# A change to a kernel

A Trainium2 kernel in Tile. Each change is traced through the code before it is run; then its result is given, and at the end why.

## The inputs

From the reference program:

~~~python
D_MODEL = 2048
BATCH = 1
SEQ = 256
DEPTH = 1
CHUNK = 64
N_META = 16
LEAD = 128
Q_BLOCK = 128
EPS = 1e-6
CONV_DIM = 512
CONV_W = 3
ML_HEADS = 4
ML_DK = 256
ML_DV = 256
ML_DIM = ML_HEADS * ML_DV
DA_HEADS = 4
DA_HD = 64
DA_VD = 2 * DA_HD
DA_DIM = DA_HEADS * DA_VD
D_FF = 5632
FFN_CONV_W = 3
N_BRANCH = 3
D_IN = 3 * CONV_DIM + 2 * ML_HEADS * ML_DK + 2 * ML_DIM + 2 * ML_HEADS + 4 * DA_HEADS * DA_HD + DA_DIM + N_BRANCH * D_MODEL
kernel_name = "hybrid_gated_conv_mlstm_diffattn_encoder"
_drawn_inputs = setup_inputs
def setup_inputs(seed: int = 0) -> dict:
    key = jax.random.key(seed)
    ks = jax.random.split(key, 24)
    nrm = lambda k, shape, s: jax.random.normal(k, shape, jnp.float32) * s
    b_if = jnp.stack([nrm(ks[5], (DEPTH, ML_HEADS), 0.1),
                      jnp.linspace(3.0, 6.0, ML_HEADS)[None, :] + nrm(ks[6], (DEPTH, ML_HEADS), 0.1)], axis=1)
    return {
        "x": nrm(ks[0], (BATCH, SEQ, D_MODEL), 1.0),
        "meta": nrm(ks[1], (N_META, D_MODEL), 1.0),
        "norm_mix": 1.0 + nrm(ks[2], (DEPTH, D_MODEL), 0.02),
        "w_in": nrm(ks[3], (DEPTH, D_MODEL, D_IN), D_MODEL ** -0.5),
        "conv_a": nrm(ks[4], (DEPTH, CONV_W, CONV_DIM), CONV_W ** -0.5),
        "b_if": b_if,
        "ml_norm": 1.0 + nrm(ks[7], (DEPTH, ML_DIM), 0.02),
        "da_lambda": nrm(ks[8], (DEPTH, 4, DA_HD), 0.1),
        "da_norm": 1.0 + nrm(ks[9], (DEPTH, DA_VD), 0.02),
        "w_br_a": nrm(ks[10], (DEPTH, CONV_DIM, D_MODEL), CONV_DIM ** -0.5),
        "w_br_m": nrm(ks[11], (DEPTH, ML_DIM, D_MODEL), ML_DIM ** -0.5),
        "w_br_d": nrm(ks[12], (DEPTH, DA_DIM, D_MODEL), DA_DIM ** -0.5),
        "w_out": nrm(ks[13], (DEPTH, D_MODEL, D_MODEL), D_MODEL ** -0.5),
        "norm_ffn": 1.0 + nrm(ks[14], (DEPTH, D_MODEL), 0.02),
        "w_up": nrm(ks[15], (DEPTH, D_MODEL, 2 * D_FF), D_MODEL ** -0.5),
        "conv_ffn": nrm(ks[16], (DEPTH, FFN_CONV_W, D_FF), FFN_CONV_W ** -0.5),
        "conv_ffn_b": nrm(ks[17], (DEPTH, D_FF), 0.02),
        "w_down": nrm(ks[18], (DEPTH, D_FF, D_MODEL), D_FF ** -0.5),
        "norm_f": 1.0 + nrm(ks[19], (D_MODEL,), 0.02),
    }
def setup_inputs(seed=0):
    import zlib
    import numpy as np
    out = dict(_drawn_inputs(seed))
    spreads = {}
    factors = {'ml_norm': 8.0, 'da_norm': 6.512, 'norm_ffn': 4.143, 'conv_ffn_b': 6.173, 'norm_f': 2.916}
    for name, (base, spread) in spreads.items():
        noise = np.random.default_rng([zlib.crc32(name.encode()), seed]).standard_normal(out[name].shape)
        drawn = base * np.exp(spread * noise) if base else spread * noise
        out[name] = __import__('jax').numpy.asarray(drawn.astype(out[name].dtype))
    for name, factor in factors.items():
        out[name] = (out[name] * factor).astype(out[name].dtype)
    return out
~~~

## The kernel

This version passes the check below.

~~~python
from collections import deque
from contextlib import ExitStack
import numpy as np
import concourse.bass as bass
import concourse.tile as tile
from concourse import mybir
from concourse._compat import with_exitstack
F32 = mybir.dt.float32
F32R = mybir.dt.float32r
AF = mybir.ActivationFunctionType
ALU = mybir.AluOpType
PSUM = bass.MemoryType.PSUM
P = 128
DM = 2048
KT = DM // P
NMETA = 16
SEQ = 256
TOK = NMETA + SEQ
SKIP = NMETA - 2
TQ = TOK - SKIP
NH = 4
FF = 5632
FT = FF // P
FG = 2
FGT = FT // FG
EPS = 1e-6
NEG = -1.0e30
LAM_INIT = 0.2
BLK = 8
HOLD = 9
HEAD, HCH = 3, 4
KTILES = [(0, 16), (16, 128), (144, 128)]
QTILES = [(14, 2, 16), (16, 128, 144), (144, 128, 272)]
ORIGIN = [15, 79, 207]
C_AX, C_AB, C_AC, C_Q, C_K, C_V, C_O = 0, 4, 8, 12, 20, 28, 36
COL_IF = 5632
COL_D = COL_IF + 2 * NH
def _const_layout():
    off, o = {}, 0
    for name, n in (
        ("mlm0", 17), ("mlm1", 145), ("mlm2", 273),
        ("dam0", 16), ("dam1", 144), ("dam2", 272),
        ("nt0_0", 17), ("nt1_0", 145), ("nt1_1", 145),
        ("nt2_0", 273), ("nt2_1", 273), ("nt2_2", 273),
        ("sel", NH * 128),
    ):
        off[name] = (o, n)
        o += n
    return off, o
COFF, CW = _const_layout()
def _constants():
    c = np.zeros((P, CW), np.float32)
    def put(name, a):
        o, n = COFF[name]
        c[: a.shape[0], o : o + n] = a
    for i, (q0, nq, nk) in enumerate(QTILES):
        t = q0 + np.arange(nq)[:, None]
        s = np.arange(nk)[None, :]
        put(f"mlm{i}", np.concatenate([np.zeros((nq, 1)), np.where(s <= t, 0.0, NEG)], 1).astype(np.float32))
        cid = lambda a: np.where(a < NMETA, 0, 1 + (a - NMETA) // 64)
        put(f"dam{i}", np.where(cid(s) <= cid(t), 0.0, NEG).astype(np.float32))
        for k, (k0, n) in enumerate(KTILES):
            if k0 >= nk:
                continue
            tt = k0 + np.arange(n)[:, None]
            ss = np.arange(-1, nk)[None, :]
            a = (tt <= ORIGIN[i]).astype(np.float32) - (tt <= ss).astype(np.float32)
            put(f"nt{i}_{k}", a)
    sel = np.zeros((NH, NH, 128), np.float32)
    for h in range(NH):
        sel[h, h] = 1.0
    put("sel", sel.reshape(NH, -1))
    return c
VEC = {}
VW = 0
for _n, _w in (("g_mix", KT), ("g_ffn", KT), ("g_f", KT), ("conv_a", 12), ("ml_norm", 8), ("da_norm", 1),
               ("conv_f", 3 * FT), ("conv_fb", FT), ("b_if", 8), ("lam", 256)):
    VEC[_n] = (VW, _w)
    VW += _w
def _blocks():
    jobs = _jobs()
    out = []
    head, jobs = jobs[:HEAD], jobs[HEAD:]
    for k in range(0, KT, HCH):
        for (name, c0), _, _ in head:
            out += [(name, i, c0) for i in range(k, k + HCH)]
    for (name, c0), k0, K in jobs:
        out += [(name, i, c0) for i in range(k0, k0 + K)]
    return out
def _jobs():
    jobs = []
    base_d = [("w_in", COL_D + i * 128) for i in range(12)]
    w = lambda i: ("w_in", i * 128)
    ga = lambda b, ct: ("w_in", COL_D + 1536 + b * DM + ct * 128)
    for h in range(NH):
        for part in range(3):
            jobs.append((base_d[part * 4 + h], 0, KT))
    for i in range(4):
        for c in (C_AX, C_AC, C_AB):
            jobs.append((w(c + i), 0, KT))
    for ct in range(KT):
        jobs.append((ga(0, ct), 0, KT))
        jobs.append((("w_br_a", ct * 128), 0, 4))
    for h in range(NH):
        for c in (C_Q, C_K, C_V, C_O):
            for j in range(2):
                jobs.append((w(c + 2 * h + j), 0, KT))
    for ct in range(KT):
        jobs.append((ga(2, ct), 0, KT))
        jobs.append((("w_br_d", ct * 128), 0, 4))
    for ct in range(KT):
        jobs.append((ga(1, ct), 0, KT))
        jobs.append((("w_br_m", ct * 128), 0, 8))
    for ct in range(KT):
        jobs.append((("w_out", ct * 128), 0, KT))
    for g in range(FG):
        for f in range(g * FGT, (g + 1) * FGT):
            jobs.append((("w_up", f * 128), 0, KT))
            jobs.append((("w_up", FF + f * 128), 0, KT))
        for ct in range(KT):
            jobs.append((("w_down", ct * 128), g * FGT, FGT))
    return jobs
NSLAB = -(-len(_blocks()) // BLK)
class Stream:
    def __init__(self, nc, pools, src, tick, ahead, nraw):
        self.nc, self.src, self.tick = nc, src, tick
        self.praw, self.psplit = pools
        self.ahead, self.nraw = ahead, nraw
        self.raw, self.part, self.after_load = {}, {}, {}
        self.nload = self.nsplit = self.n = 0
    def load_to(self, i):
        while self.nload < min(i, NSLAB):
            t = self.praw.tile([P, BLK * P], F32, tag="raw", name="w_raw")
            self.nc.sync.dma_start(t, self.src[self.nload])
            if self.nload in self.after_load:
                self.after_load[self.nload]()
            self.raw[self.nload] = t
            self.nload += 1
    def split_to(self, i):
        while self.nsplit < min(i, NSLAB):
            s = self.nsplit
            self.load_to(s + 1)
            raw = self.raw.pop(s)
            hi = self.psplit.tile([P, BLK * P], F32R, tag="hi", name="w_hi")
            lo = self.psplit.tile([P, BLK * P], F32R, tag="lo", name="w_lo")
            self.nc.scalar.copy(hi, raw)
            self.nc.vector.tensor_tensor(lo, raw, hi.bitcast(F32), op=ALU.subtract)
            self.part[s] = (hi, lo)
            self.nsplit += 1
            self.load_to(s + 1 + self.nraw)
    def block(self):
        s, j = divmod(self.n, BLK)
        self.n += 1
        if j == 0:
            self.split_to(s + 1 + self.ahead)
            self.part.pop(s - 1, None)
            self.tick()
        hi, lo = self.part[s]
        return hi[:, j * P : (j + 1) * P], lo[:, j * P : (j + 1) * P]
@with_exitstack
def encoder_layer_kernel(ctx: ExitStack, tc, xT, wst, wif, vecs, eye, consts, outT):
    nc = tc.nc
    V, S, G, T = nc.vector, nc.scalar, nc.gpsimd, nc.tensor
    base = ctx.enter_context(tc.tile_pool(name="base", bufs=1))
    praw = ctx.enter_context(tc.tile_pool(name="praw", bufs=5))
    psplit = ctx.enter_context(tc.tile_pool(name="psplit", bufs=4))
    small = ctx.enter_context(tc.tile_pool(name="small", bufs=6))
    work = ctx.enter_context(tc.tile_pool(name="work", bufs=2))
    psum = ctx.enter_context(tc.tile_pool(name="psum", bufs=8, space=PSUM))
    def bank():
        return psum.tile([P, 512], F32, tag="ps", name="ps")
    vec = base.tile([P, VW], F32, name="vec")
    ident = base.tile([P, P], F32, name="ident")
    ones = base.tile([P, P], F32, name="ones")
    V.memset(ones, 1.0)
    nhalf = base.tile([P, 4], F32, name="nhalf")
    V.memset(nhalf, -0.5)
    warm = base.tile([P, 1], F32, name="warm")
    S.activation(warm, ones[:, 0:1], AF.Copy, scale=ones[:, 0:1])
    def vs(name, i=0, n=1):
        o = VEC[name][0] + i
        return vec[:, o : o + n]
    deferred = deque()
    background = deque()
    NACT = 2
    hold = [HOLD]
    def tick():
        hold[0] -= 1
        while deferred and hold[0] < 0:
            deferred.popleft()()
        if background and hold[0] < 0:
            gens = [background[i] for i in range(min(NACT, len(background)))]
            g = gens[0]
            background.remove(g)
            try:
                next(g)
            except StopIteration:
                return
            background.insert(min(NACT - 1, len(background)), g)
    done = set()
    def mark(key, g):
        yield from g
        done.add(key)
    def drain(key=None):
        while background if key is None else key not in done:
            tick()
    stream = Stream(nc, (praw, psplit), wst, tick, ahead=3, nraw=5)
    def mm3(o, xh, xl, k, c0, c1, start, stop):
        wh, wl = stream.block()
        T.matmul(o, wh, xh[:, k, c0:c1], start=start, stop=False)
        T.matmul(o, wh, xl[:, k, c0:c1], start=False, stop=False)
        T.matmul(o, wl, xh[:, k, c0:c1], start=False, stop=stop)
    def proj(K, xh, xl, ks, c0, c1, evac):
        ps = bank()
        o = ps[:, : c1 - c0]
        for i in range(K):
            mm3(o, xh, xl, ks + i, c0, c1, i == 0, i == K - 1)
        deferred.append(lambda: evac(o))
    def split(hi, lo, src):
        S.copy(hi, src)
        V.tensor_tensor(lo, src, hi.bitcast(F32), op=ALU.subtract)
    def split_scaled(hi, lo, src, g):
        S.activation(hi, src, AF.Copy, scale=g)
        V.scalar_tensor_tensor(lo, src, g, hi.bitcast(F32), op0=ALU.mult, op1=ALU.subtract)
    def rstd_cols(acc, cols, out):
        ps = bank()
        n = len(cols)
        for j, (a, m) in enumerate(cols):
            T.matmul(ps[:m, j : j + 1], acc[:, a : a + m], ones[:, 0:1], start=True, stop=True)
        ms = small.tile([P, 4], F32, tag="ms", name="ms")
        V.memset(ms, 1.0)
        for j, (a, m) in enumerate(cols):
            V.tensor_scalar(ms[:m, j : j + 1], ps[:m, j : j + 1], 1.0 / DM, EPS, op0=ALU.mult, op1=ALU.add)
        G.tensor_tensor(out[:, :n], ms[:, :n], nhalf[:, :n], op=ALU.pow)
    def rstd_rows(cols, r, out):
        ps = bank()
        n = 0
        for j, (a, m) in enumerate(cols):
            dg = small.tile([P, P], F32, tag="dg", name="dg", bufs=2)
            V.tensor_scalar(dg[:m, :m], ident[:m, :m], r[:m, j : j + 1], None, op0=ALU.mult)
            T.matmul(ps[:, a : a + m], ones[:m, :], dg[:m, :m], start=True, stop=True)
            n = max(n, a + m)
        V.tensor_copy(out, ps[:, :n])
    x_sb = base.tile([P, KT, TOK], F32, tag="acc", name="x_sb")
    uh = base.tile([P, KT, TOK], F32R, tag="uh", name="uh")
    ul = base.tile([P, KT, TOK], F32R, tag="ul", name="ul")
    mstack = ExitStack()
    mixl = ExitStack()
    ymp = mstack.enter_context(tc.tile_pool(name="ymp", bufs=1))
    mix = mixl.enter_context(tc.tile_pool(name="mix", bufs=1))
    mwork = mixl.enter_context(tc.tile_pool(name="mwork", bufs=2))
    cst = mix.tile([P, CW], F32, name="cst")
    sqa = ymp.tile([P, HCH, TOK], F32, tag="y0", name="sqa")
    sq = ymp.tile([P, HCH, TOK], F32, tag="y1", name="sq")
    R = base.tile([P, TOK], F32, name="R")
    rcol = base.tile([P, 4], F32, name="rcol")
    def load_rest():
        nc.sync.dma_start(vec[:, KT:], vecs[:, KT:])
        nc.sync.dma_start(ident, eye)
    stream.after_load[8] = load_rest
    stream.after_load[12] = lambda: nc.sync.dma_start(cst, consts)
    nc.sync.dma_start(vec[:, :KT], vecs[:, :KT])
    for c in range(0, KT, HCH):
        for d in ((0, 2), (2, 4)) if c == 0 else ((0, HCH),):
            nc.sync.dma_start(x_sb[:, c + d[0] : c + d[1], :], xT[:, c + d[0] : c + d[1], :])
        stream.load_to((c + HCH) * HEAD // BLK)
        for k in range(c, c + HCH):
            split_scaled(uh[:, k, :], ul[:, k, :], x_sb[:, k, :], vs("g_mix", k))
        stream.split_to((c + HCH) * HEAD // BLK)
        xc = x_sb[:, c : c + HCH, :]
        if c == 0:
            G.tensor_tensor(sqa, xc, xc, op=ALU.mult)
        else:
            G.tensor_tensor(sq, xc, xc, op=ALU.mult)
            G.tensor_tensor(sqa, sqa, sq, op=ALU.add)
    G.tensor_tensor(sqa[:, 0:2, :], sqa[:, 0:2, :], sqa[:, 2:4, :], op=ALU.add)
    G.tensor_tensor(sqa[:, 0, :], sqa[:, 0, :], sqa[:, 1, :], op=ALU.add)
    def rows_gen():
        rstd_cols(sqa[:, 0, :], KTILES, rcol)
        rstd_rows(KTILES, rcol, R)
    deferred.append(rows_gen)
    def cc(name, rows=P, a=0, n=None):
        o, w = COFF[name]
        return cst[:rows, o + a : o + (w if n is None else a + n)]
    lamp = small.tile([P, 64], F32, tag="lamp", name="lamp", bufs=2)
    lam2 = mix.tile([P, 2], F32, name="lam2")
    nlam = mix.tile([P, 1], F32, name="nlam")
    dn = mix.tile([P, 1], F32, name="dn")
    def lam_setup():
        for j in range(2):
            V.scalar_tensor_tensor(lamp, vs("lam", 128 * j, 64), 1.0, vs("lam", 128 * j + 64, 64),
                                   op0=ALU.mult, op1=ALU.mult, accum_out=lam2[:, j : j + 1])
        S.activation(lam2, lam2, AF.Exp)
        V.tensor_tensor(nlam, lam2[:, 1:2], lam2[:, 0:1], op=ALU.subtract)
        V.tensor_scalar(nlam, nlam, LAM_INIT, None, op0=ALU.subtract)
        V.tensor_scalar(dn, vs("da_norm"), 1.0 - LAM_INIT, None, op0=ALU.mult)
    dqk = ymp.tile([P, NH, TQ + TOK], F32, tag="y0", name="dqk")
    dva = ymp.tile([P, NH, 3, P], F32, tag="y1", name="dva")
    dq = [dqk[:, h, :TQ] for h in range(NH)]
    dk = [dqk[:, h, TQ:] for h in range(NH)]
    dv = [dva[:, h] for h in range(NH)]
    ydh = mix.tile([P, NH, TQ], F32R, name="ydh")
    ydl = mix.tile([P, NH, TQ], F32R, name="ydl")
    def evac_scaled(dst, c0, c1):
        return lambda ps: V.tensor_tensor(dst, ps, R[:, c0:c1], op=ALU.mult)
    def transpose_keys(src, nk, nq, tag):
        ps = bank()
        dst = mwork.tile([P, 3, P], F32, tag=tag, name=tag)
        n = 0
        for j, (k0, m) in enumerate(KTILES):
            if k0 < nk:
                T.transpose(ps[:m, j * P : j * P + nq], src[:nq, k0 : k0 + m], ident[:nq, :nq])
                n += 1
        v3 = ps[:, 0 : 3 * P].rearrange("p (j q) -> p j q", j=3)
        V.tensor_copy(dst[:16, 0, :nq], v3[:16, 0, :nq])
        if n > 1:
            S.copy(dst[:, 1:n, :nq], v3[:, 1:n, :nq])
        return dst, n
    def to_tokens(src, dst):
        ps = bank()
        for j, (k0, m) in enumerate(KTILES):
            T.transpose(ps[:m, j * P : (j + 1) * P], src[:, k0 : k0 + m], ident)
        v3 = ps[:, 0 : 3 * P].rearrange("p (j q) -> p j q", j=3)
        V.tensor_copy(dst[:16, 0, :], v3[:16, 0, :])
        S.copy(dst[:, 1:3, :], v3[:, 1:3, :])
    def v_evac(dst):
        def f(ps):
            vt = mwork.tile([P, TOK], F32, tag="vt", name="vt")
            V.tensor_tensor(vt, ps, R, op=ALU.mult)
            def g():
                to_tokens(vt, dst)
                return
                yield
            background.appendleft(g())
        return f
    def diff_gen(h, i):
        q0, nq, nk = QTILES[i]
        a = q0 - SKIP
        mx = small.tile([P, 2], F32, tag="mx", name="mx")
        rs = small.tile([P, 2], F32, tag="rs", name="rs")
        pm = []
        for m in range(2):
            ps = bank()
            r = slice(64 * m, 64 * m + 64)
            T.matmul(ps[:nq, :nk], dq[h][r, a : a + nq], dk[h][r, :nk], start=True, stop=True)
            p = mwork.tile([P, TOK], F32, tag=f"p{m}", name=f"p{m}")
            V.tensor_tensor_reduce(p[:nq, :nk], ps[:nq, :nk], cc(f"dam{i}", nq), 1.0, NEG,
                                   op0=ALU.add, op1=ALU.max, accum_out=mx[:nq, m : m + 1])
            pm.append(p)
        V.tensor_scalar(mx[:nq], mx[:nq], -0.125, None, op0=ALU.mult)
        for m in range(2):
            S.activation(pm[m][:nq, :nk], pm[m][:nq, :nk], AF.Exp, bias=mx[:nq, m : m + 1], scale=0.125,
                         accum_out=rs[:nq, m : m + 1])
        V.reciprocal(rs[:nq], rs[:nq])
        V.tensor_tensor(rs[:nq, 1:2], rs[:nq, 1:2], nlam[:nq], op=ALU.mult)
        V.tensor_scalar(pm[0][:nq, :nk], pm[0][:nq, :nk], rs[:nq, 0:1], None, op0=ALU.mult)
        V.scalar_tensor_tensor(pm[0][:nq, :nk], pm[1][:nq, :nk], rs[:nq, 1:2], pm[0][:nq, :nk],
                               op0=ALU.mult, op1=ALU.add)
        yield
        aT, n = transpose_keys(pm[0], nk, nq, "aT")
        yield
        ps = bank()
        for j in range(n):
            m = KTILES[j][1]
            T.matmul(ps[:nq, :P], aT[:m, j, :nq], dv[h][:m, j, :], start=(j == 0), stop=(j == n - 1))
        o = mwork.tile([P, P], F32, tag="hs", name="o")
        os_ = mwork.tile([P, P], F32, tag="hsq", name="os")
        ss = small.tile([P, 2], F32, tag="ss", name="ss")
        S.copy(o[:nq], ps[:nq, :P])
        S.activation(os_[:nq], o[:nq], AF.Square, accum_out=ss[:nq, 0:1])
        V.tensor_scalar(ss[:nq, 1:2], ss[:nq, 0:1], 1.0 / P, EPS, op0=ALU.mult, op1=ALU.add)
        G.tensor_tensor(ss[:nq, 0:1], ss[:nq, 1:2], nhalf[:nq, 0:1], op=ALU.pow)
        V.tensor_scalar(os_[:nq], o[:nq], ss[:nq, 0:1], None, op0=ALU.mult)
        yield
        ps = bank()
        T.transpose(ps[:, :nq], os_[:nq, :], ident[:nq, :nq])
        split_scaled(ydh[:, h, a : a + nq], ydl[:, h, a : a + nq], ps[:, :nq], dn)
    def head_jobs(jobs):
        ps = [bank() for _ in jobs]
        for k0 in range(0, KT, HCH):
            for p, (c0, c1, _) in zip(ps, jobs):
                for k in range(k0, k0 + HCH):
                    mm3(p[:, : c1 - c0], uh, ul, k, c0, c1, k == 0, k == KT - 1)
        for p, (c0, c1, evac) in zip(ps, jobs):
            deferred.append(lambda p=p, c0=c0, c1=c1, evac=evac: evac(p[:, : c1 - c0]))
    def job16(c0, c1, evac):
        proj(KT, uh, ul, 0, c0, c1, evac)
    deferred.append(lam_setup)
    for h in range(NH):
        first3 = ((SKIP, TOK, evac_scaled(dq[h], SKIP, TOK)), (0, TOK, evac_scaled(dk[h], 0, TOK)),
                  (0, TOK, v_evac(dv[h])))
        if h == 0:
            head_jobs(first3)
        else:
            for j in first3:
                job16(*j)
        for i in (2, 1, 0):
            background.append(mark(("d", h, i), diff_gen(h, i)))
    yah = mix.tile([P, 4, TQ], F32R, tag="m0", name="yah")
    yal = mix.tile([P, 4, TQ], F32R, tag="m1", name="yal")
    NA = TQ + 2
    A0 = SKIP - 2
    for i in range(4):
        ax = mwork.tile([P, NA], F32, tag="ax", name="ax")
        pa = mwork.tile([P, NA], F32, tag="pa", name="pa")
        ya = mwork.tile([P, TQ], F32, tag="ya", name="ya")
        job16(A0, TOK, evac_scaled(ax, A0, TOK))
        def ac(ps, ax=ax, pa=pa, ya=ya, i=i):
            V.tensor_tensor(pa, ps, R[:, A0:TOK], op=ALU.mult)
            V.tensor_tensor(pa, pa, ax, op=ALU.mult)
            V.tensor_scalar(ya, pa[:, 0:TQ], vs("conv_a", i), None, op0=ALU.mult)
            for j in (1, 2):
                V.scalar_tensor_tensor(ya, pa[:, j : j + TQ], vs("conv_a", 4 * j + i), ya, op0=ALU.mult, op1=ALU.add)
        def ab(ps, ax=ax, ya=ya, i=i):
            V.tensor_tensor(ax[:, :TQ], ps, R[:, SKIP:TOK], op=ALU.mult)
            V.tensor_tensor(ya, ya, ax[:, :TQ], op=ALU.mult)
            split(yah[:, i, :], yal[:, i, :], ya)
        job16(A0, TOK, ac)
        job16(SKIP, TOK, ab)
    merged = base.tile([P, KT, TQ], F32, tag="acc", name="merged")
    def gate(ct, K, bh, bl, done):
        sg = work.tile([P, TQ], F32, tag="sg", name="sg")
        def ge(ps):
            V.tensor_tensor(sg, ps, R[:, SKIP:TOK], op=ALU.mult)
            S.activation(sg, sg, AF.Sigmoid)
        job16(SKIP, TOK, ge)
        proj(K, bh, bl, 0, 0, TQ, lambda ps: done(ct, sg, ps))
    def first(ct, sg, ps):
        V.tensor_tensor(merged[:, ct, :], ps, sg, op=ALU.mult)
    def second(ct, sg, ps):
        V.tensor_tensor(sg, ps, sg, op=ALU.mult)
        V.tensor_tensor(merged[:, ct, :], merged[:, ct, :], sg, op=ALU.add)
    for ct in range(KT):
        gate(ct, 4, yah, yal, first)
    wif_raw = mix.tile([P, KT, 8], F32, name="wif_raw")
    wifh = mix.tile([P, KT, 8], F32R, name="wifh")
    wifl = mix.tile([P, KT, 8], F32R, name="wifl")
    S.dma_start(wif_raw, wif)
    lif = mix.tile([P, 3, 8], F32, name="lif")
    crow = [mix.tile([NH, 1 + q[2]], F32, name=f"crow{i}") for i, q in enumerate(QTILES)]
    nb = mix.tile([P, 3, NH], F32, name="nb")
    def gates_gen():
        split(wifh, wifl, wif_raw)
        V.memset(lif, 0.0)
        yield
        ps = bank()
        for k in range(KT):
            T.matmul(ps[:8, :TOK], wifh[:, k, :], uh[:, k, :], start=(k == 0), stop=False)
            T.matmul(ps[:8, :TOK], wifh[:, k, :], ul[:, k, :], start=False, stop=False)
            T.matmul(ps[:8, :TOK], wifl[:, k, :], uh[:, k, :], start=False, stop=(k == KT - 1))
        lr = mwork.tile([8, TOK], F32, tag="vt", name="lr")
        V.tensor_tensor(lr, ps[:8, :TOK], R[:8, :], op=ALU.mult)
        yield
        ps = bank()
        for j, (k0, m) in enumerate(KTILES):
            T.transpose(ps[:m, 8 * j : 8 * j + 8], lr[:, k0 : k0 + m], ident[:8, :8])
            V.tensor_tensor(lif[:m, j, :], ps[:m, 8 * j : 8 * j + 8], vs("b_if", 0, 8)[:m], op=ALU.add)
        f = lif[:, :, 4:8]
        y = small.tile([P, 3, 4], F32, tag="lsy", name="lsy")
        z = small.tile([P, 3, 4], F32, tag="lsz", name="lsz")
        z2 = small.tile([P, 3, 4], F32, tag="lsz2", name="lsz2")
        V.tensor_scalar(z, f, -1.0, None, op0=ALU.mult)
        V.tensor_tensor(y, f, z, op=ALU.min)
        S.activation(y, y, AF.Exp)
        V.tensor_scalar(z, y, 2.0, None, op0=ALU.add)
        V.reciprocal(z, z)
        V.tensor_tensor(z, z, y, op=ALU.mult)
        V.tensor_tensor(z2, z, z, op=ALU.mult)
        V.tensor_scalar(y, z2, 1.0 / 17, 1.0 / 15, op0=ALU.mult, op1=ALU.add)
        for d in (13, 11, 9, 7, 5, 3, 1):
            V.tensor_tensor(y, y, z2, op=ALU.mult)
            V.tensor_scalar(y, y, 1.0 / d, None, op0=ALU.add)
        V.tensor_tensor(y, y, z, op=ALU.mult)
        V.tensor_scalar(f, f, 0.0, None, op0=ALU.min)
        V.scalar_tensor_tensor(f, y, -2.0, f, op0=ALU.mult, op1=ALU.add)
        yield
        for i, (q0, nq, nk) in enumerate(QTILES):
            ps = bank()
            kk = [j for j in range(3) if KTILES[j][0] < nk]
            for j in kk:
                m = KTILES[j][1]
                T.matmul(ps[:NH, : 1 + nk], lif[:m, j, 4:8], cc(f"nt{i}_{j}", m), start=(j == 0), stop=False)
            for j in kk:
                k0, m = KTILES[j]
                T.matmul(ps[:NH, 1 + k0 : 1 + k0 + m], lif[:m, j, 0:4], ident[:m, :m], start=False, stop=(j == kk[-1]))
            V.tensor_copy(crow[i], ps[:NH, : 1 + nk])
            ps = bank()
            for j in kk:
                m = KTILES[j][1]
                T.matmul(ps[:nq, :NH], cc(f"nt{i}_{j}", m, 1 + q0, nq), lif[:m, j, 4:8], start=(j == 0), stop=(j == kk[-1]))
            V.tensor_copy(nb[:nq, i, :], ps[:nq, :NH])
            yield
    qh, kh, vh, soh, ym = {}, {}, {}, {}, {}
    def ml_gen(h, i):
        q0, nq, nk = QTILES[i]
        a = q0 - SKIP
        st = small.tile([P, 8], F32, tag="st", name="st")
        nm, den, em, r, ss = (st[:nq, j : j + 1] for j in range(5))
        cps = bank()
        T.matmul(cps[:nq, : 1 + nk], cc("sel", NH, h * P, nq), crow[i], start=True, stop=True)
        qk = bank()
        for j in range(2):
            T.matmul(qk[:nq, :nk], qh[h][:, j, a : a + nq], kh[h][:, j, :nk], start=(j == 0), stop=(j == 1))
        w = mwork.tile([P, 1 + TOK], F32, tag="p0", name="w")
        V.tensor_tensor_reduce(w[:nq, : 1 + nk], cps[:nq, : 1 + nk], cc(f"mlm{i}", nq), 1.0, NEG,
                               op0=ALU.add, op1=ALU.max, accum_out=nm)
        V.tensor_scalar(nm, nm, -1.0, None, op0=ALU.mult)
        S.activation(w[:nq, 1 : 1 + nk], w[:nq, 1 : 1 + nk], AF.Exp, bias=nm)
        S.activation(em, nb[:nq, i, h : h + 1], AF.Exp, bias=nm)
        V.scalar_tensor_tensor(w[:nq, 1 : 1 + nk], qk[:nq, :nk], 1.0 / 16, w[:nq, 1 : 1 + nk],
                               op0=ALU.mult, op1=ALU.mult, accum_out=den)
        V.scalar_tensor_tensor(r, den, -1.0, den, op0=ALU.mult, op1=ALU.max)
        V.tensor_tensor(r, r, em, op=ALU.max)
        V.reciprocal(r, r)
        yield
        sT, n = transpose_keys(w[:, 1:], nk, nq, "aT")
        yield
        ps = bank()
        for j in range(n):
            m = KTILES[j][1]
            T.matmul(ps[:nq, :256], sT[:m, j, :nq], vh[h][:m, j, :], start=(j == 0), stop=(j == n - 1))
        hs = mwork.tile([P, 256], F32, tag="hs", name="hs")
        h2 = mwork.tile([P, 256], F32, tag="hsq", name="hsq")
        S.activation(hs[:nq], ps[:nq, :256], AF.Copy, scale=r)
        S.activation(h2[:nq], hs[:nq], AF.Square, accum_out=ss)
        V.tensor_scalar(em, ss, 1.0 / 256, EPS, op0=ALU.mult, op1=ALU.add)
        G.tensor_tensor(ss, em, nhalf[:nq, 0:1], op=ALU.pow)
        V.tensor_scalar(h2[:nq], hs[:nq], ss, None, op0=ALU.mult)
        yield
        ps = bank()
        for j in range(2):
            T.transpose(ps[:, j * P : j * P + nq], h2[:nq, j * P : (j + 1) * P], ident[:nq, :nq])
        y = mwork.tile([P, 2, P], F32, tag="p1", name="ymt")
        V.tensor_tensor(y[:, :, :nq], ps[:, 0:256].rearrange("p (j q) -> p j q", j=2)[:, :, :nq],
                        soh[h][:, :, a : a + nq], op=ALU.mult)
        if not ym:
            drain(("d", NH - 1, 0))
            ym["h"] = ymp.tile([P, 8, TQ], F32R, tag="y0", name="ymh")
            ym["l"] = ymp.tile([P, 8, TQ], F32R, tag="y1", name="yml")
        ymh, yml = ym["h"], ym["l"]
        split(ymh[:, 2 * h : 2 * h + 2, a : a + nq], yml[:, 2 * h : 2 * h + 2, a : a + nq], y[:, :, :nq])
    qk_sb = [(mix.tile([P, 4, TQ], F32, tag=f"m{2 * j}", name=f"qh{j}"),
              mix.tile([P, 4, TOK], F32, tag=f"m{2 * j + 1}", name=f"kh{j}")) for j in range(2)]
    background.append(gates_gen())
    for h in range(NH):
        if h > 1:
            drain(("m", h - 2, 0))
        qh[h], kh[h] = (t[:, 2 * (h % 2) : 2 * (h % 2) + 2, :] for t in qk_sb[h // 2])
        vh[h] = mix.tile([P, 3, 256], F32, tag="vh", name=f"vh{h}", bufs=2)
        soh[h] = mix.tile([P, 2, TQ], F32, tag="so", name=f"so{h}", bufs=2)
        for j in range(2):
            job16(SKIP, TOK, evac_scaled(qh[h][:, j, :], SKIP, TOK))
        for j in range(2):
            job16(0, TOK, evac_scaled(kh[h][:, j, :], 0, TOK))
        for j in range(2):
            job16(0, TOK, v_evac(vh[h][:, :, j * P : (j + 1) * P]))
        for j in range(2):
            def oe(ps, h=h, j=j):
                so = soh[h][:, j, :]
                V.tensor_tensor(so, ps, R[:, SKIP:TOK], op=ALU.mult)
                S.activation(so, so, AF.Sigmoid)
                V.tensor_scalar(so, so, vs("ml_norm", 2 * h + j), None, op0=ALU.mult)
            job16(SKIP, TOK, oe)
        for i in (2, 1, 0):
            deferred.append(lambda h=h, i=i: background.append(mark(("m", h, i), ml_gen(h, i))))
    for ct in range(KT):
        gate(ct, 4, ydh, ydl, second)
    tick()
    drain()
    mixl.close()
    mh_stack = mstack
    mhp = mh_stack.enter_context(tc.tile_pool(name="mhp", bufs=1))
    mh = mhp.tile([P, KT, TQ], F32R, name="mh")
    ml = mhp.tile([P, KT, TQ], F32R, name="ml")
    def third(ct, sg, ps):
        second(ct, sg, ps)
        split(mh[:, ct, :], ml[:, ct, :], merged[:, ct, :])
    for ct in range(KT):
        gate(ct, 8, ym["h"], ym["l"], third)
    tick()
    h2 = base.tile([P, KT, TQ], F32, tag="acc", name="h2")
    fh = base.tile([P, KT, TOK], F32R, tag="uh", name="fh")
    fl = base.tile([P, KT, TOK], F32R, tag="ul", name="fl")
    acc = base.tile([P, TQ], F32, name="acc2")
    R2 = base.tile([P, TQ], F32, name="R2")
    rc2 = base.tile([P, 4], F32, name="rc2")
    for ct in range(KT):
        xr = mhp.tile([P, TQ], F32, tag="xr", name="xr", bufs=3)
        nc.sync.dma_start(xr, xT[:, ct, SKIP:TOK])
        def oe(ps, ct=ct, xr=xr):
            h = h2[:, ct, :]
            V.tensor_tensor(h, ps, xr, op=ALU.add)
            split_scaled(fh[:, ct, :TQ], fl[:, ct, :TQ], h, vs("g_ffn", ct))
            if ct == 0:
                S.activation(acc, h, AF.Square)
            else:
                sq = mhp.tile([P, TQ], F32, tag="sq2", name="sq2", bufs=2)
                S.activation(sq, h, AF.Square)
                G.tensor_tensor(acc, acc, sq, op=ALU.add)
        proj(KT, mh, ml, 0, 0, TQ, oe)
    F_TILES = [(0, 128), (128, 128), (256, 2)]
    def r2():
        rstd_cols(acc, F_TILES, rc2)
        rstd_rows(F_TILES, rc2, R2)
    deferred.append(r2)
    while deferred:
        deferred.popleft()()
    mstack.close()
    actp = ctx.enter_context(tc.tile_pool(name="actp", bufs=1))
    fwork = ctx.enter_context(tc.tile_pool(name="fwork", bufs=2))
    A = {}
    def up_a(f, t):
        def e(ps):
            a = fwork.tile([P, TQ], F32, tag="fa", name="fa")
            V.tensor_tensor(a, ps, R2, op=ALU.mult)
            V.tensor_scalar(t, a[:, 2:TQ], vs("conv_f", 2 * FT + f), vs("conv_fb", f), op0=ALU.mult, op1=ALU.add)
            for j in (1, 0):
                V.scalar_tensor_tensor(t, a[:, j : j + SEQ], vs("conv_f", j * FT + f), t, op0=ALU.mult, op1=ALU.add)
            S.activation(t, t, AF.Gelu)
        return e
    def up_b(f, t):
        def e(ps):
            b = fwork.tile([P, SEQ], F32, tag="fb", name="fb")
            V.tensor_tensor(b, ps, R2[:, 2:TQ], op=ALU.mult)
            V.tensor_tensor(b, b, t, op=ALU.mult)
            split(A["h"][:, f % FGT, :], A["l"][:, f % FGT, :], b)
        return e
    last = []
    acc3 = base.tile([P, SEQ], F32, name="acc3")
    for g in range(FG):
        for f in range(g * FGT, (g + 1) * FGT):
            t = fwork.tile([P, SEQ], F32, tag="ft", name="ft")
            proj(KT, fh, fl, 0, 0, TQ, up_a(f, t))
            if f == g * FGT:
                A["h"] = actp.tile([P, FGT, SEQ], F32R, tag="ah", name="ah")
                A["l"] = actp.tile([P, FGT, SEQ], F32R, tag="al", name="al")
            proj(KT, fh, fl, 0, 2, TQ, up_b(f, t))
        def down(ct, g=g):
            def e(ps):
                h = h2[:, ct, 2:TQ]
                V.tensor_tensor(h, ps, h, op=ALU.add)
                if g < FG - 1:
                    return
                if ct == 0:
                    S.activation(acc3, h, AF.Square)
                else:
                    sq = fwork.tile([P, SEQ], F32, tag="sq2", name="sq2")
                    S.activation(sq, h, AF.Square)
                    if ct == KT - 1:
                        last.append(sq)
                    else:
                        G.tensor_tensor(acc3, acc3, sq, op=ALU.add)
                S.activation(h, h, AF.Copy, scale=vs("g_f", ct))
            return e
        for ct in range(KT):
            proj(FGT, A["h"], A["l"], 0, 0, SEQ, down(ct))
    while deferred:
        deferred.popleft()()
    rc3 = base.tile([P, 4], F32, name="rc3")
    ps = bank()
    for j in range(2):
        for a in (acc3, last[0]):
            T.matmul(ps[:, j : j + 1], a[:, j * P : (j + 1) * P], ones[:, 0:1], start=(a is acc3), stop=(a is not acc3))
    V.tensor_scalar(rc3[:, 2:4], ps[:, 0:2], 1.0 / DM, EPS, op0=ALU.mult, op1=ALU.add)
    G.tensor_tensor(rc3[:, 0:2], rc3[:, 2:4], nhalf[:, 0:2], op=ALU.pow)
    R3 = bank()
    for j in range(2):
        dg = small.tile([P, P], F32, tag="dg", name="dg", bufs=2)
        V.tensor_scalar(dg, ident, rc3[:, j : j + 1], None, op0=ALU.mult)
        T.matmul(R3[:, j * P : (j + 1) * P], ones, dg, start=True, stop=True)
    OC = 2
    for c in range(0, KT, OC):
        hv = h2[:, c : c + OC, 2:TQ]
        V.tensor_tensor(hv, hv, R3[:, :SEQ].unsqueeze(1).broadcast_to([P, OC, SEQ]), op=ALU.mult)
        (nc.sync, S)[c // OC % 2].dma_start(outT[:, c : c + OC, :], hv)
def kernel(**inputs):
    import concourse.bacc as _bacc
    import concourse.tile as _tile
    from concourse.bass_utils import run_bass_kernel_spmd as _run
    a = {k: np.asarray(v) for k, v in inputs.items()}
    f32 = np.float32
    x = np.concatenate([a["meta"], a["x"][0]], axis=0)
    xT = np.ascontiguousarray(x.T.reshape(KT, P, TOK).transpose(1, 0, 2))
    w = {"w_in": a["w_in"][0], "w_br_a": a["w_br_a"][0], "w_br_m": a["w_br_m"][0], "w_br_d": a["w_br_d"][0],
         "w_out": a["w_out"][0], "w_up": a["w_up"][0], "w_down": a["w_down"][0]}
    wst = np.zeros((NSLAB, P, BLK * P), f32)
    for b, (name, k, c0) in enumerate(_blocks()):
        s, j = divmod(b, BLK)
        wst[s, :, j * P : (j + 1) * P] = w[name][k * P : (k + 1) * P, c0 : c0 + P]
    wif = np.ascontiguousarray(w["w_in"][:, COL_IF : COL_IF + 8].reshape(KT, P, 8).transpose(1, 0, 2))
    cols = lambda v: v.reshape(-1, P).T
    conv = lambda v: np.concatenate([cols(v[j]) for j in range(3)], axis=1)
    rows = lambda v: np.broadcast_to(v.reshape(1, -1), (P, v.size))
    vecs = np.ascontiguousarray(np.concatenate([
        cols(a["norm_mix"][0]), cols(a["norm_ffn"][0]), cols(a["norm_f"]),
        conv(a["conv_a"][0]), cols(a["ml_norm"][0]), cols(a["da_norm"][0]),
        conv(a["conv_ffn"][0]), cols(a["conv_ffn_b"][0]),
        rows(a["b_if"][0]), rows(a["da_lambda"][0]),
    ], axis=1))
    nc = _bacc.Bacc("TRN2", target_bir_lowering=False, num_devices=1)
    arrays, args = {}, []
    for name, v in (("xT", xT), ("wst", wst), ("wif", wif), ("vecs", vecs), ("eye", np.eye(P, dtype=f32)), ("consts", _constants())):
        arrays[f"in_{name}"] = v
        args.append(nc.dram_tensor(f"in_{name}", v.shape, mybir.dt.from_np(v.dtype), kind="ExternalInput").ap())
    args.append(nc.dram_tensor("out_0", (P, KT, SEQ), F32, kind="ExternalOutput").ap())
    with _tile.TileContext(nc) as tc:
        encoder_layer_kernel(tc, *args)
    r = _run(nc, [arrays], core_ids=[0])
    o = np.asarray(r.results[0]["out_0"])
    return np.ascontiguousarray(o.transpose(2, 1, 0).reshape(1, SEQ, DM))
~~~

## The check

Each version is built for the chip and then run in the instruction-level simulator with its race detector on. The run must end, and the outputs must be finite and agree with the reference within bounds. A version can fail by a data race, a semaphore race, a deadlock, NaN or inf, wrong values, a read of memory that it has not written, or a refusal by the build. The simulator fills memory that was never written with NaN and refuses most reads of bytes that still belong to an earlier tile. Tile gives a tile its slot at its first write; tiles of one tag take their slots in the order in which the code first writes them, while other ready work may be reordered; a deadlock over slots is found when the kernel is built.

## Change 1, to the kernel above

~~~diff
--- before.py
+++ after.py
@@ -183,20 +183,24 @@
     deferred = deque()
     background = deque()
     NACT = 2
-    hold = [HOLD]
+    now = [0]
+    def later(fn, ticks=0):
+        deferred.append((now[0] + 1 + ticks, fn))
+    def flush(all=False):
+        while deferred and (all or deferred[0][0] <= now[0]):
+            deferred.popleft()[1]()
     def tick():
-        hold[0] -= 1
-        while deferred and hold[0] < 0:
-            deferred.popleft()()
-        if background and hold[0] < 0:
-            gens = [background[i] for i in range(min(NACT, len(background)))]
-            g = gens[0]
+        now[0] += 1
+        if background and now[0] > HOLD:
+            i = 0
+            g = background[i]
             background.remove(g)
             try:
                 next(g)
+                background.insert(min(NACT - 1, len(background)), g)
             except StopIteration:
-                return
-            background.insert(min(NACT - 1, len(background)), g)
+                pass
+        flush()
     done = set()
     def mark(key, g):
         yield from g
@@ -215,7 +219,7 @@
         o = ps[:, : c1 - c0]
         for i in range(K):
             mm3(o, xh, xl, ks + i, c0, c1, i == 0, i == K - 1)
-        deferred.append(lambda: evac(o))
+        later(lambda: evac(o))
     def split(hi, lo, src):
         S.copy(hi, src)
         V.tensor_tensor(lo, src, hi.bitcast(F32), op=ALU.subtract)
@@ -275,10 +279,8 @@
             G.tensor_tensor(sqa, sqa, sq, op=ALU.add)
     G.tensor_tensor(sqa[:, 0:2, :], sqa[:, 0:2, :], sqa[:, 2:4, :], op=ALU.add)
     G.tensor_tensor(sqa[:, 0, :], sqa[:, 0, :], sqa[:, 1, :], op=ALU.add)
-    def rows_gen():
-        rstd_cols(sqa[:, 0, :], KTILES, rcol)
-        rstd_rows(KTILES, rcol, R)
-    deferred.append(rows_gen)
+    later(lambda: rstd_cols(sqa[:, 0, :], KTILES, rcol), HOLD - 1)
+    later(lambda: rstd_rows(KTILES, rcol, R), HOLD)
     def cc(name, rows=P, a=0, n=None):
         o, w = COFF[name]
         return cst[:rows, o + a : o + (w if n is None else a + n)]
@@ -382,10 +384,10 @@
                 for k in range(k0, k0 + HCH):
                     mm3(p[:, : c1 - c0], uh, ul, k, c0, c1, k == 0, k == KT - 1)
         for p, (c0, c1, evac) in zip(ps, jobs):
-            deferred.append(lambda p=p, c0=c0, c1=c1, evac=evac: evac(p[:, : c1 - c0]))
+            later(lambda p=p, c0=c0, c1=c1, evac=evac: evac(p[:, : c1 - c0]))
     def job16(c0, c1, evac):
         proj(KT, uh, ul, 0, c0, c1, evac)
-    deferred.append(lam_setup)
+    later(lam_setup)
     for h in range(NH):
         first3 = ((SKIP, TOK, evac_scaled(dq[h], SKIP, TOK)), (0, TOK, evac_scaled(dk[h], 0, TOK)),
                   (0, TOK, v_evac(dv[h])))
@@ -473,7 +475,8 @@
         V.tensor_tensor(y, y, z, op=ALU.mult)
         V.tensor_scalar(f, f, 0.0, None, op0=ALU.min)
         V.scalar_tensor_tensor(f, y, -2.0, f, op0=ALU.mult, op1=ALU.add)
-        yield
+        for _ in range(5):
+            yield
         for i, (q0, nq, nk) in enumerate(QTILES):
             ps = bank()
             kk = [j for j in range(3) if KTILES[j][0] < nk]
@@ -562,7 +565,7 @@
                 V.tensor_scalar(so, so, vs("ml_norm", 2 * h + j), None, op0=ALU.mult)
             job16(SKIP, TOK, oe)
         for i in (2, 1, 0):
-            deferred.append(lambda h=h, i=i: background.append(mark(("m", h, i), ml_gen(h, i))))
+            later(lambda h=h, i=i: background.append(mark(("m", h, i), ml_gen(h, i))))
     for ct in range(KT):
         gate(ct, 4, ydh, ydl, second)
     tick()
@@ -599,12 +602,9 @@
                 G.tensor_tensor(acc, acc, sq, op=ALU.add)
         proj(KT, mh, ml, 0, 0, TQ, oe)
     F_TILES = [(0, 128), (128, 128), (256, 2)]
-    def r2():
-        rstd_cols(acc, F_TILES, rc2)
-        rstd_rows(F_TILES, rc2, R2)
-    deferred.append(r2)
-    while deferred:
-        deferred.popleft()()
+    flush(True)
+    later(lambda: rstd_cols(acc, F_TILES, rc2), 1)
+    later(lambda: rstd_rows(F_TILES, rc2, R2), 3)
     mstack.close()
     actp = ctx.enter_context(tc.tile_pool(name="actp", bufs=1))
     fwork = ctx.enter_context(tc.tile_pool(name="fwork", bufs=2))
@@ -654,8 +654,7 @@
             return e
         for ct in range(KT):
             proj(FGT, A["h"], A["l"], 0, 0, SEQ, down(ct))
-    while deferred:
-        deferred.popleft()()
+    flush(True)
     rc3 = base.tile([P, 4], F32, name="rc3")
     ps = bank()
     for j in range(2):
~~~

### Trace

1. The diff, in order.
 - `hold` is replaced by the counter `now`. `later` stores a due tick `now + 1 + ticks`. `flush` pops the queue head while its due tick is reached. `tick` counts up, steps one background generator if `now > HOLD`, and only then flushes.
 - `proj` queues its evacuation with `later`; this concerns one PSUM bank per job.
 - `rows_gen` is split: `rstd_cols` with `HOLD - 1`, `rstd_rows` with `HOLD` (`sqa`, `rcol`, `R`, two banks).
 - `head_jobs` and `lam_setup` use `later` (three banks; `lam2`, `nlam`, `dn`).
 - `gates_gen` yields five times before the `crow` and `nb` stage.
 - The `ml_gen` appends go through `later`.
 - The second norm: `flush(True)`, then `rstd_cols` with 1 and `rstd_rows` with 3 (`acc`, `rc2`, `R2`), queued before `mstack.close()`.
 - The last drain becomes `flush(True)`.

2. Tick arithmetic. `tick` is called from `block()` only when `j == 0`, so once per 8 blocks; the `load_to` and `split_to` calls in the x loop do not tick. When `later(lambda: rstd_cols(...), HOLD - 1)` runs, `now` is 0, so its due tick is 0+1+8 = 9. `rstd_rows` gets 0+1+9 = 10. `lam_setup` gets 1, but it stands third in a queue that looks only at `deferred[0][0]`.

3. First trips. `head_jobs` consumes 3 × 16 = 48 blocks, with ticks at n = 0, 8, 16, 24, 32, 40, leaving `now` = 6. At each of these the queue head is due at 9, so nothing is popped. The three head evacuations are then queued with due tick 7, behind `rstd_cols`, `rstd_rows` and `lam_setup`. Next, `background.append(mark(("d", h, i), diff_gen(h, i)))` puts the three h = 0 generators into `background`.

4. Head 1. Its q job ticks at n = 48 and 56, giving `now` = 7 and 8, with nothing popped; its evacuation is queued with due tick 9. Its k job ticks at n = 64, `now` = 9: `now[0] > HOLD` is 9 > 9, false, so no generator runs; `flush` pops `rstd_cols` (9 <= 9) and stops at `rstd_rows` (10 > 9). At n = 72, `now` becomes 10.

5. Are banks short here? Three head banks, q1 and k1 make five; `rstd_cols` takes a sixth and `rstd_rows` a seventh. Eight slots of tag `ps` exist, and each tile's release depends on accessors traced earlier or at this tick. The suspicion closes.

6. Tick 10, which is where the order inside `tick` matters. Question: is `dq[0]` written before the first `diff_gen` stage reads it? The lines are `now[0] += 1`, then `if background and now[0] > HOLD:` (10 > 9, true), `g = background[i]` with i = 0, `next(g)`, and only last `flush()`. `background[0]` is `diff_gen(0, 2)`, because `v_evac` for head 0, which would `appendleft`, is still in the queue.

7. What that stage traces: QTILES[2] = (144, 128, 272), a = 130. The first instruction is `T.matmul(ps[:nq, :nk], dq[h][r, a : a + nq], dk[h][r, :nk], start=True, stop=True)`, reading columns 130:258 and 258:530 of `dqk[:, 0]`. The only writers of these bytes under that name are the head evacuations `V.tensor_tensor(dst, ps, R[:, c0:c1], op=ALU.mult)` from `evac_scaled`. Both are still in `deferred`, behind `rstd_rows`, due 10. They are traced by the `flush()` that ends this same tick, after the reads. Could the flush at tick 9 have emitted them? Step 4 says no: it stops at the due tick 10.

8. Could the scheduler put the writes first? Tile derives RAW, WAR and WAW from the order in which instructions are traced. A matmul traced before the evacuation becomes a reader that the later write must follow, so no edge makes it wait for the data. `dqk` has tag "y0", whose single slot was `sqa`'s, and Tile gives a slot at first write; at this read `dqk` has had none. The bytes are therefore either unassigned or still those of `sqa`, whose column sums `rstd_cols` read at tick 9. The matmul has no valid data on any schedule.

9. A second instance in the same stage: `V.tensor_tensor(rs[:nq, 1:2], rs[:nq, 1:2], nlam[:nq], op=ALU.mult)` reads `nlam`, whose writer is `lam_setup`. That entry also waits behind `rstd_rows` and is traced only in tick 10's `flush()`. So `nlam` is read with no earlier write as well. In the old code `tick` emptied the queue before taking a generator, which placed both writers first.

10. Is `cst` loaded by then? `after_load[12]` fires when slab 12 is loaded. At n = 72, s = 9, `split_to(13)` splits through slab 12 and loads ahead, so the DMA is traced before `cc("dam2", nq)` is read. This closes.

11. `gates_gen`'s extra yields: the `lif` tile is complete before them. `crow` and `nb` come after, and `ml_gen` enters `background` only after `gates_gen`. With NACT = 2, a generator is reinserted at position 1, so an older `diff_gen` and the gates alternate. Whether the gates finish before the first `ml_gen` starts depends on many ticks: head 0 of the mLSTM takes 8 jobs × 2 = 16 ticks before its append. No failure is shown here, and step 7 comes much earlier.

12. The second norm: the queue is empty after `flush(True)`. With now = N, `rstd_cols` is due N+2 and `rstd_rows` N+4. The first `up_a` evacuation is queued after two ticks with due N+3, behind both, so `R2` is traced before its reader. `acc`, `rc2` and `R2` live in `base`, not under `mstack`. This closes.

13. Weighing. The fault of step 7 lies in fixed trace order: the first background step, at tick 10, reads `dqk` (and `nlam`) before any write to them is traced. It needs no unlucky timing and precedes everything else. The simulator fills unwritten memory with NaN and refuses bytes of an earlier tile, so a refused read is the likeliest form. NaN downstream or an objection at the build are less likely faces of the same fault. The forecast is a read of memory that was never written or still belongs to another tile.

Verdict before the run: it reads memory that it has not written, or goes out of bounds (chance of passing: 4 in 100).

### Result

The version read memory that it had not written, or went out of bounds.

~~~text
RuntimeError: Attempt to read data for sbuf tensor dqk_197 (id: 46) accessed memory that's potentially conflicting with
  - sqa_94 (line 257, id: 15)
~~~

## Trying a fix

Steps 6 to 8 found this fault: the message's `dqk_197` is the tile that `diff_gen(0, 2)` reads at tick 10, and `sqa_94` is the earlier tile of tag "y0". Step 9's `nlam` shares it. A repair must run `flush()` before `next(g)` in `tick`.

~~~diff
--- before.py
+++ after.py
@@ -192,4 +192,5 @@
     def tick():
         now[0] += 1
+        flush()
         if background and now[0] > HOLD:
             i = 0
@@ -201,5 +202,4 @@
             except StopIteration:
                 pass
-        flush()
     done = set()
     def mark(key, g):
~~~

At tick 10 the flush now traces `R`, `nlam`, `dq[0]` and `dk[0]` first, and head 0's `to_tokens` step precedes `diff_gen(0, 2)`. Due ticks, split norms and extra yields stay. Seven banks at most are in use around tick 10. The gates need 11 steps from about tick 89, while the first `ml_gen` is appended near tick 105. The delayed `R2` is traced before its first reader. The remaining risk is a hidden second fault. Chance of passing: 93 in 100.

The patched version passed the check.

The pass confirms that flushing first removes the refused read; the patched version was not run on a chip. It cures the fault, giving up the change's generator-before-flush order in `tick`. "A repair must run `flush()` before `next(g)`" is too strong: holding the generators back until their writers are traced would do. "Seven banks at most" leaves out the eighth request, by `to_tokens` at tick 10, made after head 0's evacuations. The run proves no hunk alone.

## Why change 1 failed

The deciding rules are Tile's: dependencies follow trace order and, as the check's text says, a tile gets its slot at its first write. Before the change, `tick` emptied `deferred` before taking a generator, so even a direct `background.append` was safe. A chip would be harmed too (not run), since the matmul would multiply bytes the evacuations had not yet written.

The trace in hindsight. The trace's forecast was right, and steps 6 and 7 decided it. The tick and due values of steps 2 to 4 recount correctly.

Step 5 is false for change 1 in "`rstd_rows` a seventh": at tick 10 `diff_gen` requests two banks in between, so `rstd_rows` makes the ninth request. In the patched version it makes the seventh, because the flush comes first. Step 5's clause that each release depends on accessors traced by this tick is false for k1, whose last matmuls and evacuation (due 11) are traced later; this does no harm, since k1 only keeps its own bank.

The message settles step 8's alternative in favour of `sqa`. Step 9's second fault, `nlam`, is gone from the patched version, where tick 10's flush traces `lam_setup` before any `diff_gen` step.

Step 11 is false in "an older `diff_gen` and the gates alternate". The 12 `diff_gen` generators of 4 steps each and the 4 `to_tokens` steps make 52 steps, which in the patched version fill ticks 10 to 61, while `gates_gen` is appended only after 704 blocks, at `now` = 88. A `to_tokens` step takes tick 99, so the gates' 11 steps end at tick 100, and the first `ml_gen` is appended at tick 105. The open timing question can thus be counted out, and the pass agrees.

To carry over. When deferred work gains due ticks, or the generator step moves ahead of the flush, check by hand the first tick that steps a generator, and then the first step of each later one: every tile that a step reads must have its writer traced already, and a writer that waits in the queue must have been popped. An append made directly to the background list is not held behind writers queued earlier.
